# A change to a kernel

A Trainium2 kernel in Tile for eight cores. Each change is traced through the code before it is run; then its result is given, and at the end why.

## The inputs

From the reference program:

~~~python
D_MODEL = 1024
BATCH = 1
SEQ = 1024
DEPTH = 1
CHUNK = 64
D_MIX = D_MODEL
POOL_WIDTH = D_MIX // 2
POOL_WINDOWS = (2, 4, 8, 16)
POOL_GROUPS = len(POOL_WINDOWS)
POOL_CH = POOL_WIDTH // POOL_GROUPS
HEAD_DIM = 64
N_Q_HEADS = (D_MIX - POOL_WIDTH) // HEAD_DIM
N_KV_HEADS = 2
Q_PER_KV = N_Q_HEADS // N_KV_HEADS
WINDOW = 128
N_WIN_CHUNKS = WINDOW // CHUNK
D_FF = 4 * D_MODEL
Q_WIDTH = N_Q_HEADS * HEAD_DIM
KV_WIDTH = N_KV_HEADS * HEAD_DIM
IN_WIDTH = POOL_WIDTH + Q_WIDTH + 2 * KV_WIDTH
NORM_EPS = 1e-6
MASK_VALUE = -1e30
kernel_name = "hybrid_pool_swa_sink_alibi_trunk"
_drawn_inputs = setup_float32
def setup_float32(seed: int = 0) -> dict:
    key = jax.random.key(0)
    ks = jax.random.split(key, 12)
    f32 = jnp.float32
    x = jax.random.normal(ks[0], (BATCH, SEQ, D_MODEL), f32)
    norm1_g = 1.0 + 0.05 * jax.random.normal(ks[1], (DEPTH, D_MODEL), f32)
    w_in = jax.random.normal(ks[2], (DEPTH, D_MODEL, IN_WIDTH), f32) * D_MODEL ** -0.5
    pool_w = jax.random.normal(ks[3], (DEPTH, POOL_GROUPS, POOL_CH, POOL_CH), f32) * POOL_CH ** -0.5
    pool_scale = 1.0 + 0.1 * jax.random.normal(ks[4], (DEPTH, POOL_WIDTH), f32)
    q_norm_g = 1.0 + 0.05 * jax.random.normal(ks[5], (DEPTH, HEAD_DIM), f32)
    k_norm_g = 1.0 + 0.05 * jax.random.normal(ks[6], (DEPTH, HEAD_DIM), f32)
    sinks = 0.5 * jax.random.normal(ks[7], (DEPTH, N_Q_HEADS), f32)
    w_out = jax.random.normal(ks[8], (DEPTH, D_MIX, D_MODEL), f32) * D_MIX ** -0.5
    norm2_g = 1.0 + 0.05 * jax.random.normal(ks[9], (DEPTH, D_MODEL), f32)
    w_up = jax.random.normal(ks[10], (DEPTH, D_MODEL, D_FF), f32) * D_MODEL ** -0.5
    w_down = jax.random.normal(ks[11], (DEPTH, D_FF, D_MODEL), f32) * D_FF ** -0.5
    return {"x": x, "norm1_g": norm1_g, "w_in": w_in, "pool_w": pool_w,
            "pool_scale": pool_scale, "q_norm_g": q_norm_g, "k_norm_g": k_norm_g,
            "sinks": sinks, "w_out": w_out, "norm2_g": norm2_g,
            "w_up": w_up, "w_down": w_down}
def setup_float32(seed=0):
    import zlib
    import numpy as np
    out = dict(_drawn_inputs(seed))
    spreads = {}
    factors = {'q_norm_g': 7.525, 'k_norm_g': 7.373, 'sinks': 8.0}
    for name, (base, spread) in spreads.items():
        noise = np.random.default_rng([zlib.crc32(name.encode()), seed]).standard_normal(out[name].shape)
        drawn = base * np.exp(spread * noise) if base else spread * noise
        out[name] = __import__('jax').numpy.asarray(drawn.astype(out[name].dtype))
    for name, factor in factors.items():
        out[name] = (out[name] * factor).astype(out[name].dtype)
    return out
def setup_inputs():
    return {k: jnp.asarray(v).astype(jnp.bfloat16) for k, v in setup_float32(0).items()}
~~~

## The kernel

This version passes the check below. Lines that stand in the diff are not repeated here, as marked.

~~~python
import math
import ml_dtypes
import numpy as np
from concourse import bass, mybir
from concourse.libnrt import (
    PhysicalAddress,
    get_dma_mask_from_physical,
    logical_to_physical_core_id,
)
F32 = mybir.dt.float32
BF16 = mybir.dt.bfloat16
ACT = mybir.ActivationFunctionType
ALU = mybir.AluOpType
AX = mybir.AxisListType
POOL = mybir.EngineType.Pool
SP = mybir.EngineType.SP
PE = mybir.EngineType.PE
DVE = mybir.EngineType.DVE
ACTE = mybir.EngineType.Activation
P = 128
D = 1024
# ... lines 22 to 37 stand in the diff
    j = np.arange(128)
    dist = np.abs((i % 64)[:, None] + 64 - j[None, :]).astype(np.float32)
    tab = np.zeros((NCORES, ROWS, 8, 128), np.float32)
    for h in range(8):
# ... lines 42 to 48 stand in the diff
    for r in range(NCORES):
        for g, w in enumerate(WINDOWS):
            for t in range(128):
                tg = r * 128 + t
                cnt = min(tg + 1, w)
                for s in range(t - cnt + 1, t + 1):
                    if s >= 0:
                        own[r, s, g, t] += 1.0 / cnt
                    else:
                        halo[r, 64 + s, g, t] += 1.0 / cnt
                own[r, t, g, t] -= 1.0
    return (
        own.reshape(NCORES, 128, 512).astype(ml_dtypes.bfloat16),
        halo.reshape(NCORES, 64, 64).astype(ml_dtypes.bfloat16),
    )
def _route(arm, rank):
    first = arm.logical - arm.logical % 8
    phys = logical_to_physical_core_id(first + rank, arm.node_id_4, trn_type="TRN2")
    pa = PhysicalAddress.from_phys(phys)
    return pa, get_dma_mask_from_physical(arm.pa.phys, phys)
def kernel(tc, ins, outs):
    nc = tc.nc
    ident_d = nc.inline_tensor(np.eye(128, dtype=ml_dtypes.bfloat16), name="c_ident")
    bias_d = nc.inline_tensor(_bias_table(), name="c_bias")
    own_t, halo_t = _pool_tables()
    pown_d = nc.inline_tensor(own_t, name="c_pown")
    phalo_d = nc.inline_tensor(halo_t, name="c_phalo")
    with (
        tc.sbuf_pool(name="sb", bufs=1) as sb,
# ... lines 78 to 90 stand in the diff
def _body(tc, nc, ins, outs, cc, sb, wk, pp, h2p, part_r, gat, ident_d, bias_d, pown_d, phalo_d):
    out = outs[0]
# ... lines 93 to 100 stand in the diff
        return pp.tile([P, 512], F32, tag=f"b{b}", name=name)
    def bankh(b, name):
        return pp.tile([P, 1024], BF16, tag=f"b{b}", name=name)
    mm = nc.tensor.matmul
    tr = nc.tensor.transpose
    nc.scalar.preload_act_table_set("natural_log_exp_and_others")
# ... lines 107 to 116 stand in the diff
            if a <= k < b:
                return wqkv[i][:, k - a, :]
    def load_wqkv(i):
        a, b = kchunks[i]
        nc.sync.dma_start(wqkv[i][:], w_in_v[:, a:b, 512:1280])
    ident = st([P, P], BF16, "ident")
    nc.scalar.dma_start(ident[:], ident_d[:, :])
    g1 = st([P, KD], BF16, "g1")
    nc.scalar.dma_start(g1[:], ins["norm1_g"][0].rearrange("(p k) -> p k", k=KD))
    gqb = st([P, 2, 64], BF16, "gqb")
    nc.scalar.dma_start(gqb[:, 0, :], ins["q_norm_g"][0].partition_broadcast(P))
    nc.scalar.dma_start(gqb[:, 1, :], ins["k_norm_g"][0].partition_broadcast(P))
# ... lines 129 to 151 stand in the diff
    nc.sync.dma_start(phalo[:].rearrange("p g t -> p (g t)"), phalo_d[bass.ds(pid, 1), :, :].rearrange("o p f -> (o p) f"))
    poolw = st([P, 4, P], BF16, "poolw")
    nc.sync.dma_start(poolw[:], pool_w[0].rearrange("g c d -> c g d"))
    w_out_v = w_out[0].rearrange("(e p) d -> p e d", p=P)
# ... lines 156 to 171 stand in the diff
    for c in range(4):
        tp = bankh(1 + c, f"xtp{c}")
        tpv = tp[:, 0:384].rearrange("p (k s) -> p k s", s=192)
# ... lines 175 to 181 stand in the diff
            )
        else:
# ... lines 184 to 210 stand in the diff
        f = dict(start=k == 0, stop=k == KD - 1)
# ... lines 212 to 225 stand in the diff
            if w == 1:
# ... lines 227 to 285 stand in the diff
    qT = [st([P, 2, P], BF16, f"qT{a}") for a in range(2)]
    def q_tr(a):
        for t in range(2):
            o = 256 + 256 * a + 128 * t
            tr(tq[:, o : o + 128], qn[:, 2 * a + t].rearrange("p g d -> p (g d)"), ident[:])
    def s_mm(a):
        for t in range(2):
# ... lines 293 to 364 stand in the diff
                for e in range(2):
                    mm(
                        ov[64 * e : 64 * e + 64, 2 * g + a, 64 * n : 64 * n + 64],
                        v[:, n, 64 * g : 64 * g + 64],
                        pT[:, 4 * a + 2 * g + e, 64 * n : 64 * n + 64],
                        start=True,
                        stop=True,
# ... lines 372 to 448 stand in the diff
    def row_stats():
        for c in range(2):
            cs = slice(512 * c, 512 * c + 512)
            sq3 = wk.tile([P, 512], F32, name="sq3", tag="sq3")
            nc.scalar.activation(sq3[:], x1_ps[c][:], ACT.Square, accum_out=ss2[:, c : c + 1])
            nc.vector.tensor_copy(x1[:, cs], x1_ps[c][:])
        ms2 = st([P, 1], F32, "ms2")
# ... lines 456 to 503 stand in the diff
            pa, mask = _route(arm, 0)
            eng = [e for e in range(16) if mask >> e & 1][:8]
            m8 = sum(1 << e for e in eng)
            cc.remote_dma(gat[c][:, r, :], fin[:], remote_sem=s_g[c], pid=pa.pnc, routing_id=pa.rid, dma_engine_mask=m8)
            if r == 0:
                cc.wait_inc(s_g[c], 8 * NCORES, acquire=[gat[c][:]])
                nc.sync.dma_start(out[0].rearrange("(r p) d -> p r d", p=P)[:, :, cs], gat[c][:])
~~~

## The check

Each version is built for the chip and then run in the instruction-level simulator with its race detector on. The run must end, and the outputs must be finite and agree with the reference within bounds. A version can fail by a data race, a semaphore race, a deadlock, NaN or inf, wrong values, a read of memory that it has not written, or a refusal by the build. The simulator fills memory that was never written with NaN and refuses most reads of bytes that still belong to an earlier tile. Tile gives a tile its slot at its first write; tiles of one tag take their slots in the order in which the code first writes them, while other ready work may be reordered; a deadlock over slots is found when the kernel is built. The race detector takes semaphore waits and drains, with what follows from them, as order. Queue order serves between TensorE's matmuls and transposes, except in the row-tile case below; on another engine it does not order a compute instruction's write after an earlier compute instruction's read, whatever the distance. It also counts as data races, when nothing orders them, two engines on one PSUM bank and 32-partition quadrant, reads included; two matmuls from different row tiles of one tiling mode into one bank and quadrant; and two Pool instructions in which different Q7 cores both read or both write the same 16 partitions, the cores being counted from each operand's start partition. A wait on an engine's compute instruction covers its earlier compute instructions. Most reads of SBUF or PSUM bytes last written under another tensor's name are refused, padding included.

## Change 1, to the kernel above

~~~diff
--- before.py
+++ after.py
@@ -22,16 +22,18 @@
 KD = D // P
 NCORES = 8
 ROWS = 128
-FF = 2048
+FF = 1024
+NPART = 3
 NFB = FF // P
 WINDOWS = (2, 4, 8, 16)
 EPS = 1e-6
-CHUNKS = ((0, 320), (320, 320), (640, 256), (896, 128))
+KEYS = 129
+CHUNKS = ((0, 384), (384, 384), (768, 256))
 NCH = len(CHUNKS)
 def input_shard_spec():
     return {
-        "w_up": (None, None, "hbm"),
-        "w_down": (None, "hbm", None),
+        "w_up": (None, None, ("core_b", "hbm")),
+        "w_down": (None, ("core_b", "hbm"), None),
     }
 def _bias_table():
     i = np.arange(ROWS)
@@ -42,7 +44,9 @@
         tab[:, :, h, :] = -(2.0 ** (-(h + 1))) * dist
     tab[0, :64, :, :64] = -1e30
     tab = tab.reshape(NCORES, ROWS, 2, 2, 2, 128).transpose(0, 1, 3, 2, 4, 5)
-    return np.ascontiguousarray(tab).reshape(NCORES, ROWS, 1024).astype(ml_dtypes.bfloat16)
+    ext = np.zeros((NCORES, ROWS, 2, 2, 2, KEYS), np.float32)
+    ext[..., :128] = tab
+    return ext.reshape(NCORES, ROWS, 8 * KEYS).astype(ml_dtypes.bfloat16)
 def _pool_tables():
     own = np.zeros((NCORES, 128, 4, 128), np.float32)
     halo = np.zeros((NCORES, 64, 4, 16), np.float32)
@@ -78,13 +82,13 @@
         tc.sbuf_pool(name="work", bufs=2) as wk,
         tc.psum_pool(name="ps", bufs=1) as pp,
     ):
-        h2p = sb.tile([P, KD * ROWS], BF16, name="h2p")
-        part_r = sb.tile([P, D], BF16, name="part_r")
+        h2p = sb.tile([P, NPART, KD * ROWS], BF16, name="h2p")
+        part_r = [sb.tile([P, D], BF16, name=f"part_r{j}") for j in range(NPART)]
         gat = [sb.tile([P, NCORES, w], BF16, name=f"gat{c}") for c, (_, w) in enumerate(CHUNKS)]
         with tc.collective(
             replica_groups=[list(range(NCORES))],
-            shared_outs=[h2p[:], part_r[:]] + [g[:] for g in gat],
-            sems=2 + NCH,
+            shared_outs=[h2p[:]] + [p[:] for p in part_r] + [g[:] for g in gat],
+            sems=1 + NPART + NCH,
         ) as cc:
             with tc.manual_schedule(engines={PE, DVE, ACTE, SP}):
                 _body(tc, nc, ins, outs, cc, sb, wk, pp, h2p, part_r, gat, ident_d, bias_d, pown_d, phalo_d)
@@ -93,8 +97,9 @@
     x = ins["x"]
     w_in, pool_w, w_out = ins["w_in"], ins["pool_w"], ins["w_out"]
     w_up, w_down = ins["w_up"], ins["w_down"]
-    s_h2, s_part = cc.sems[0], cc.sems[1]
-    s_g = cc.sems[2:]
+    s_h2 = cc.sems[0]
+    s_part = cc.sems[1 : 1 + NPART]
+    s_g = cc.sems[1 + NPART :]
     def st(shape, dt, name):
         return sb.tile(shape, dt, name=name)
     def bank(b, name):
@@ -107,10 +112,12 @@
     warm = st([P, 512], BF16, "warm")
     nc.vector.memset(warm[:], 0.0)
     wps = bank(0, "wps")
-    for _ in range(9):
-        mm(wps[:], warm[:, 0:128], warm[:], start=True, stop=True)
+    def keep_warm(ps, n):
+        for _ in range(n):
+            mm(ps[:], warm[:, 0:128], warm[:], start=True, stop=True)
+    keep_warm(wps, 9)
     w_in_v = w_in[0].rearrange("(p k) e -> p k e", k=KD)
-    kchunks = ((0, 2), (2, 5), (5, 8))
+    kchunks = ((0, 3), (3, 6), (6, 8))
     wqkv = [st([P, b - a, 768], BF16, f"wqkv{i}") for i, (a, b) in enumerate(kchunks)]
     def wq(k):
         for i, (a, b) in enumerate(kchunks):
@@ -129,23 +136,21 @@
     load_wqkv(0)
     pid = nc.sync.partition_id()
     xw1 = st([P, D], BF16, "xw1")
-    xw0 = st([P, D], BF16, "xw0")
+    xw0 = st([64, D], BF16, "xw0")
     nc.sync.dma_start(xw1[:], x[0, bass.ds(pid * 128, 128), :])
-    nc.sync.dma_start(xw0[0:64], x[0, bass.ds((pid * 128 + 960) % 1024, 64), :])
+    nc.sync.dma_start(xw0[:], x[0, bass.ds((pid * 128 + 960) % 1024, 64), :])
     load_wqkv(1)
-    nc.sync.dma_start(xw0[64:128], x[0, bass.ds(pid * 128, 64), :])
     load_wqkv(2)
     sinkb = st([P, 8], BF16, "sinkb")
     nc.gpsimd.dma_start(sinkb[:], ins["sinks"][0].partition_broadcast(P))
-    rowp = st([4, P], BF16, "rowp")
-    nc.gpsimd.dma_start(rowp[:], ins["pool_scale"][0].rearrange("(g p) -> g p", p=P))
-    g2 = st([P, KD], BF16, "g2")
-    nc.gpsimd.dma_start(g2[:], ins["norm2_g"][0].rearrange("(p k) -> p k", k=KD))
-    bias = st([P, 1024], BF16, "bias")
+    rowp = st([12, P], BF16, "rowp")
+    nc.gpsimd.dma_start(rowp[0:4], ins["pool_scale"][0].rearrange("(g p) -> g p", p=P))
+    nc.gpsimd.dma_start(rowp[4:12], ins["norm2_g"][0].rearrange("(g p) -> g p", p=P))
+    wu = [st([P, 4, 512], BF16, f"wu{i}") for i in range(2)]
+    nc.sync.dma_start(wu[0][:], w_in_v[:, 0:4, 0:512])
+    bias = st([P, 8 * KEYS], BF16, "bias")
     nc.sync.dma_start(bias[:], bias_d[bass.ds(pid, 1), :, :].rearrange("o p f -> (o p) f"))
-    wu = [st([P, 4, 512], BF16, f"wu{i}") for i in range(2)]
-    for i in range(2):
-        nc.sync.dma_start(wu[i][:], w_in_v[:, 4 * i : 4 * i + 4, 0:512])
+    nc.sync.dma_start(wu[1][:], w_in_v[:, 4:8, 0:512])
     pown = st([P, 4, P], BF16, "pown")
     nc.sync.dma_start(pown[:].rearrange("p g t -> p (g t)"), pown_d[bass.ds(pid, 1), :, :].rearrange("o p f -> (o p) f"))
     phalo = st([64, 4, 16], BF16, "phalo")
@@ -156,16 +161,14 @@
     wo = [st([P, 4, D], BF16, f"wo{i}") for i in range(2)]
     for i in range(2):
         nc.sync.dma_start(wo[i][:], w_out_v[:, 4 * i : 4 * i + 4, :])
-    w_up_v = w_up[0].rearrange("(p k) f -> p k f", k=KD)
-    wup = [st([P, KD, 512], BF16, f"wup{i}") for i in range(4)]
+    w_up_v = w_up[0].rearrange("(k p) f -> p k f", p=P)
+    wup = [st([P, KD, 256], BF16, f"wup{i}") for i in range(4)]
     for i in range(4):
-        nc.sync.dma_start(wup[i][:], w_up_v[:, :, 512 * i : 512 * i + 512])
-    w_dn_v = w_down[0].rearrange("(f p) d -> p f d", p=P)
-    wdn = [st([P, 4, D], BF16, f"wdn{i}") for i in range(4)]
-    for i in range(4):
-        nc.sync.dma_start(wdn[i][:], w_dn_v[:, 4 * i : 4 * i + 4, :])
+        nc.sync.dma_start(wup[i][:], w_up_v[:, :, 256 * i : 256 * i + 256])
     g1f = st([P, KD], F32, "g1f")
     nc.vector.tensor_copy(g1f[:], g1[:])
+    identf = st([64, 64], F32, "identf")
+    nc.vector.tensor_copy(identf[:], ident[0:64, 0:64])
     xT = st([P, KD, 192], BF16, "xT")
     xw1v = xw1[:].rearrange("s (p k) -> s k p", k=KD)
     xw0v = xw0[:].rearrange("s (p k) -> s k p", k=KD)
@@ -175,7 +178,7 @@
         for kk in range(2):
             tr(tpv[:, kk, 64:192], xw1v[:, 2 * c + kk, :], ident[:])
         for kk in range(2):
-            tr(tpv[:, kk, 0:64], xw0v[0:64, 2 * c + kk, :], ident[0:64, 0:64])
+            tr(tpv[:, kk, 0:64], xw0v[:, 2 * c + kk, :], ident[0:64, 0:64])
         if c % 2 == 0:
             nc.vector.tensor_tensor(
                 xT[:, 2 * c : 2 * c + 2, :], tpv, g1f[:, 2 * c : 2 * c + 2].unsqueeze(2).to_broadcast([P, 2, 192]), ALU.mult
@@ -184,27 +187,13 @@
             for kk in range(2):
                 k = 2 * c + kk
                 nc.scalar.activation(xT[:, k, :], tpv[:, kk, :], ACT.Copy, scale=g1f[:, k : k + 1])
-    ssx = st([P, 2], F32, "ssx")
+    ssx = st([P, 1], F32, "ssx")
+    ssh = st([64, 1], F32, "ssh")
     sqs = wk.tile([P, D], F32, name="sqs", tag="sqs")
-    nc.scalar.activation(sqs[:], xw1[:], ACT.Square, accum_out=ssx[:, 1:2])
+    nc.scalar.activation(sqs[:], xw1[:], ACT.Square, accum_out=ssx[:])
     sqs2 = wk.tile([P, D], F32, name="sqs2", tag="sqs")
-    nc.scalar.activation(sqs2[:], xw0[:], ACT.Square, accum_out=ssx[:, 0:1])
-    varx = st([P, 2], F32, "varx")
-    nc.vector.tensor_scalar(varx[:], ssx[:], 1.0 / D, EPS, ALU.mult, ALU.add)
-    epst = st([P, 2], F32, "epst")
-    nc.vector.tensor_scalar(epst[:], varx[:], EPS, None, ALU.mult)
-    rsx = st([P, 2], F32, "rsx")
-    lnx = st([P, 2], F32, "lnx")
-    nc.scalar.activation(lnx[:], varx[:], ACT.Ln)
-    nc.scalar.activation(rsx[:], lnx[:], ACT.Exp, scale=-0.5)
-    gqk = st([P, 64], F32, "gqk")
-    nc.vector.scalar_tensor_tensor(gqk[:], gqb[:, 0, :], 1.0 / math.sqrt(64.0), gqb[:, 1, :], ALU.mult, ALU.mult)
-    sinkf = st([P, 2, 2, 2], F32, "sinkf")
-    nc.vector.tensor_copy(sinkf[:], sinkb[:].rearrange("p (g a t) -> p a g t", g=2, a=2))
-    nsink = st([P, 2, 2, 2], F32, "nsink")
-    nc.vector.tensor_scalar(nsink[:], sinkf[:], -1.0, None, ALU.mult)
-    g2f = st([P, KD], F32, "g2f")
-    nc.vector.tensor_copy(g2f[:], g2[:])
+    nc.scalar.activation(sqs2[0:64], xw0[:], ACT.Square, accum_out=ssh[:])
+    sx_ps = bank(0, "sx_ps")
     q_ps = bank(5, "q_ps")
     kv_ps = [bank(6 + W, f"kv_ps{W}") for W in range(2)]
     for k in range(KD):
@@ -212,14 +201,33 @@
         for W in range(2):
             mm(kv_ps[W][:, 0:256], xT[:, k, 64 * W : 64 * W + 128], wq(k)[:, 512:768], **f)
         mm(q_ps[:], xT[:, k, 64:192], wq(k)[:, 0:512], **f)
-    s_ps = [[None, None], [None, None]]
-    s_ps[0] = [bank(0, "sA0"), bank(4, "sA1")]
+        if k == 5:
+            mm(sx_ps[64:128, 0:1], identf[:], ssx[0:64, :], start=True, stop=True)
+    varx = st([P, 2], F32, "varx")
+    nc.vector.tensor_scalar(varx[:, 1:2], ssx[:], 1.0 / D, EPS, ALU.mult, ALU.add)
+    nc.vector.tensor_scalar(varx[0:64, 0:1], ssh[:], 1.0 / D, EPS, ALU.mult, ALU.add)
+    nc.vector.tensor_scalar(varx[64:128, 0:1], sx_ps[64:128, 0:1], 1.0 / D, EPS, ALU.mult, ALU.add)
+    eps8 = st([P, 8], F32, "eps8")
+    nc.vector.tensor_scalar(
+        eps8[:, 0:4].rearrange("p (w g) -> p w g", g=2), varx[:].unsqueeze(2).to_broadcast([P, 2, 2]), EPS, None, ALU.mult
+    )
+    nc.vector.tensor_scalar(eps8[:, 4:8], varx[:, 1:2].to_broadcast([P, 4]), EPS, None, ALU.mult)
+    rsx = st([P, 2], F32, "rsx")
+    lnx = st([P, 2], F32, "lnx")
+    nc.scalar.activation(lnx[:], varx[:], ACT.Ln)
+    nc.scalar.activation(rsx[:], lnx[:], ACT.Exp, scale=-0.5)
+    gqk = st([P, 64], F32, "gqk")
+    nc.vector.scalar_tensor_tensor(gqk[:], gqb[:, 0, :], 1.0 / math.sqrt(64.0), gqb[:, 1, :], ALU.mult, ALU.mult)
+    colps = bankh(4, "colps")
+    tr(colps[:, 0:12], rowp[:, :], ident[0:12, 0:12])
+    colp = st([P, 12], F32, "colp")
+    s_ps = [[bank(0, "sA0"), bank(4, "sA1")], None]
+    u1_ps = bank(1, "u1_ps")
+    u0_ps = bank(2, "u0_ps")
     def bias_mm(a):
         for g in range(2):
-            o = 512 * a + 256 * g
-            mm(s_ps[a][g][:, 0:256], ident[:], bias[:, o : o + 256], start=True, stop=False)
-    u1_ps = bank(1, "u1_ps")
-    u0_ps = bank(2, "u0_ps")
+            o = (4 * a + 2 * g) * KEYS
+            mm(s_ps[a][g][:, 0 : 2 * KEYS], ident[:], bias[:, o : o + 2 * KEYS], start=True, stop=False)
     def u_mm(w, k0, k1):
         for k in range(k0, k1):
             f = dict(start=k == 0, stop=k == KD - 1)
@@ -227,59 +235,48 @@
                 mm(u1_ps[:], xT[:, k, 64:192], wu[k // 4][:, k % 4, :], **f)
             else:
                 mm(u0_ps[0:64, :], xT[:, k, 0:64], wu[k // 4][:, k % 4, :], **f)
-    bias_mm(0)
-    u_mm(1, 0, 8)
-    ksq = st([P, 2, 2, 64], F32, "ksq")
+    sq8 = st([P, 8, 64], F32, "sq8")
+    sqB = st([P, 4, 64], F32, "sqB")
+    qsv = q_ps[:].rearrange("p (g a e) -> p a g e", g=2, a=2)
+    qv = q_ps[:].rearrange("p (g a t d) -> p a g t d", g=2, a=2, t=2)
     for W in range(2):
-        nc.scalar.activation(ksq[:, W].rearrange("p g d -> p (g d)"), kv_ps[W][:, 0:128], ACT.Square)
-    qv = q_ps[:].rearrange("p (g a t d) -> p a g t d", g=2, a=2, t=2)
-    qsq = [st([P, 2, 2, 64], F32, f"qsq{a}") for a in range(2)]
-    for a in range(2):
-        for g in range(2):
-            nc.scalar.activation(qsq[a][:, g], qv[:, a, g], ACT.Square)
-    kg = st([P, 2, 2, 64], F32, "kg")
-    ssk = st([P, 2, 2], F32, "ssk")
-    ssq = [st([P, 2, 2], F32, f"ssq{a}") for a in range(2)]
-    vark = st([P, 2, 2], F32, "vark")
-    varq = [st([P, 2, 2], F32, f"varq{a}") for a in range(2)]
-    rk = st([P, 2, 2], F32, "rk")
-    rq = [st([P, 2, 2], F32, f"rq{a}") for a in range(2)]
+        nc.scalar.activation(
+            sq8[:, 2 * W : 2 * W + 2, :].rearrange("p g d -> p (g d)"), kv_ps[W][:, 0:128], ACT.Square
+        )
+    nc.scalar.activation(
+        sq8[:, 4:8, :].rearrange("p (g t) d -> p g (t d)", g=2), qsv[:, 0], ACT.Square
+    )
+    nc.scalar.activation(sqB[:].rearrange("p (g t) d -> p g (t d)", g=2), qsv[:, 1], ACT.Square)
+    kg = st([P, 4, 64], F32, "kg")
     for W in range(2):
         nc.vector.tensor_tensor(
-            kg[:, W],
+            kg[:, 2 * W : 2 * W + 2],
             kv_ps[W][:, 0:128].rearrange("p (g d) -> p g d", d=64),
             gqk[:].unsqueeze(1).to_broadcast([P, 2, 64]),
             ALU.mult,
         )
-    nc.vector.reduce_sum(ssk[:], ksq[:], axis=AX.X)
-    for W in range(2):
-        nc.vector.tensor_scalar(vark[:, W], ssk[:, W], 1.0 / 64, epst[:, W : W + 1], ALU.mult, ALU.add)
-    nc.scalar.activation(vark[:], vark[:], ACT.Ln)
-    nc.scalar.activation(rk[:], vark[:], ACT.Exp, scale=-0.5)
-    for a in range(2):
-        nc.vector.reduce_sum(ssq[a][:], qsq[a][:], axis=AX.X)
-        nc.vector.tensor_scalar(varq[a][:], ssq[a][:], 1.0 / 64, epst[:, 1:2], ALU.mult, ALU.add)
-        nc.scalar.activation(varq[a][:], varq[a][:], ACT.Ln)
-        nc.scalar.activation(rq[a][:], varq[a][:], ACT.Exp, scale=-0.5)
-        if a == 0:
-            kn = st([P, 2, 2, 64], BF16, "kn")
-            nc.vector.tensor_tensor(
-                kn[:].rearrange("p w g d -> p (w g) d"),
-                kg[:].rearrange("p w g d -> p (w g) d"),
-                rk[:].rearrange("p w g -> p (w g)").unsqueeze(2).to_broadcast([P, 4, 64]),
-                ALU.mult,
-            )
+    nc.vector.tensor_copy(colp[:], colps[:, 0:12])
+    ss8, r8 = st([P, 8], F32, "ss8"), st([P, 8], F32, "r8")
+    ssB, rB = st([P, 4], F32, "ssB"), st([P, 4], F32, "rB")
+    nc.vector.reduce_sum(ss8[:], sq8[:], axis=AX.X)
+    nc.vector.scalar_tensor_tensor(ss8[:], ss8[:], 1.0 / 64, eps8[:], ALU.mult, ALU.add)
+    nc.scalar.activation(ss8[:], ss8[:], ACT.Ln)
+    nc.scalar.activation(r8[:], ss8[:], ACT.Exp, scale=-0.5)
+    nc.vector.reduce_sum(ssB[:], sqB[:], axis=AX.X)
+    nc.vector.scalar_tensor_tensor(ssB[:], ssB[:], 1.0 / 64, eps8[:, 4:8], ALU.mult, ALU.add)
+    nc.scalar.activation(ssB[:], ssB[:], ACT.Ln)
+    nc.scalar.activation(rB[:], ssB[:], ACT.Exp, scale=-0.5)
+    kn = st([P, 4, 64], BF16, "kn")
+    nc.vector.tensor_tensor(kn[:], kg[:], r8[:, 0:4].unsqueeze(2).to_broadcast([P, 4, 64]), ALU.mult)
     qn = st([P, 4, 2, 64], BF16, "qn")
     for a in range(2):
         for g in range(2):
+            rr = (r8[:, 4:8] if a == 0 else rB[:])[:, 2 * g : 2 * g + 2]
             nc.vector.tensor_tensor(
-                qn[:, 2 * a : 2 * a + 2, g, :],
-                qv[:, a, g],
-                rq[a][:, g].unsqueeze(2).to_broadcast([P, 2, 64]),
-                ALU.mult,
+                qn[:, 2 * a : 2 * a + 2, g, :], qv[:, a, g], rr.unsqueeze(2).to_broadcast([P, 2, 64]), ALU.mult
             )
     v = st([P, 2, 128], BF16, "v")
-    for W in range(2):
+    def v_evac(W):
         nc.scalar.activation(v[:, W, :], kv_ps[W][:, 128:256], ACT.Copy, scale=rsx[:, W : W + 1])
     tq = bankh(3, "tq")
     kT = st([P, 2, P], BF16, "kT")
@@ -293,72 +290,90 @@
             for g in range(2):
                 for n in range(2):
                     mm(
-                        s_ps[a][g][64 * n : 64 * n + 64, 128 * t : 128 * t + 128],
+                        s_ps[a][g][64 * n : 64 * n + 64, KEYS * t : KEYS * t + 128],
                         qT[a][64 * g : 64 * g + 64, t, 64 * n : 64 * n + 64],
                         kT[64 * g : 64 * g + 64, n, :],
                         start=False,
                         stop=t == 1,
                     )
+    u1 = st([P, 512], BF16, "u1")
+    u0 = st([64, 512], BF16, "u0")
+    u_mm(1, 0, 4)
+    u_mm(0, 0, 4)
     for W in range(2):
-        tr(tq[:, 128 * W : 128 * W + 128], kn[:, W].rearrange("p g d -> p (g d)"), ident[:])
+        tr(tq[:, 128 * W : 128 * W + 128], kn[:, 2 * W : 2 * W + 2].rearrange("p g d -> p (g d)"), ident[:])
+    v_evac(0)
+    nc.scalar.copy(kT[:].rearrange("p w j -> p (w j)"), tq[:, 0:256])
+    nc.vector.tensor_copy(
+        bias[:].rearrange("p (a g t j) -> p a g t j", a=2, g=2, j=KEYS)[:, :, :, :, 128],
+        sinkb[:].rearrange("p (g a t) -> p a g t", g=2, a=2),
+    )
+    bias_mm(0)
     q_tr(0)
-    nc.vector.tensor_copy(kT[:].rearrange("p w j -> p (w j)"), tq[:, 0:256])
     nc.scalar.copy(qT[0][:].rearrange("p t i -> p (t i)"), tq[:, 256:512])
-    u_mm(0, 0, 3)
     q_tr(1)
+    nc.vector.tensor_copy(qT[1][:].rearrange("p t i -> p (t i)"), tq[:, 512:768])
+    u_mm(1, 4, 6)
     s_mm(0)
-    nc.scalar.copy(qT[1][:].rearrange("p t i -> p (t i)"), tq[:, 512:768])
+    u_mm(1, 6, 8)
+    v_evac(1)
     s_ps[1] = [bank(5, "sB0"), bank(6, "sB1")]
     bias_mm(1)
     s_mm(1)
-    u_mm(0, 3, 8)
+    u_mm(0, 4, 8)
+    nc.scalar.activation(u1[:], u1_ps[:], ACT.Copy, scale=rsx[:, 1:2])
     def stat(name):
         return st([P, 2, 2, 2], F32, name)
-    mx, nm, se, den, rec = stat("mx"), stat("nm"), stat("se"), stat("den"), stat("rec")
-    pe = st([P, 8, 128], BF16, "pe")
+    nm, den, rec = stat("nm"), stat("den"), stat("rec")
+    pe = st([P, 8, KEYS + 1], BF16, "pe")
     pn = st([P, 8, 128], BF16, "pn")
     pT = st([P, 8, P], BF16, "pT")
     abT = st([P, 8, P], BF16, "abT")
-    u1 = st([P, 512], BF16, "u1")
-    u0 = st([64, 512], BF16, "u0")
-    def sm_max(a):
+    for a in range(2):
         for g in range(2):
-            nc.vector.reduce_max(mx[:, a, g], s_ps[a][g][:, 0:256].rearrange("p (t j) -> p t j", j=128), axis=AX.X)
-            nc.vector.scalar_tensor_tensor(nm[:, a, g], mx[:, a, g], -1.0, nsink[:, a, g], ALU.mult, ALU.min)
-        nc.vector.tensor_tensor(se[:, a], sinkf[:, a], nm[:, a], ALU.add)
-    def sm_exp(a):
-        for g in range(2):
+            nc.vector.reduce_max(
+                nm[:, a, g],
+                s_ps[a][g][:, 0 : 2 * KEYS].rearrange("p (t j) -> p t j", j=KEYS),
+                axis=AX.X,
+                negate=True,
+            )
             for t in range(2):
                 nc.scalar.activation(
-                    pe[:, 4 * a + 2 * g + t, :],
-                    s_ps[a][g][:, 128 * t : 128 * t + 128],
+                    pe[:, 4 * a + 2 * g + t, 0:KEYS],
+                    s_ps[a][g][:, KEYS * t : KEYS * t + KEYS],
                     ACT.Exp,
                     bias=nm[:, a, g, t : t + 1],
                     accum_out=den[:, a, g, t : t + 1],
                 )
-            if g == 0:
-                nc.scalar.activation(se[:, a], se[:, a], ACT.Exp)
+    nc.scalar.activation(u0[:], u0_ps[0:64, :], ACT.Copy, scale=rsx[0:64, 0:1])
     def sm_norm(a):
         for g in range(2):
-            nc.vector.tensor_tensor(den[:, a, g], den[:, a, g], se[:, a, g], ALU.add)
             nc.vector.reciprocal(rec[:, a, g], den[:, a, g])
             for t in range(2):
                 i = 4 * a + 2 * g + t
-                nc.vector.tensor_scalar(pn[:, i, :], pe[:, i, :], rec[:, a, g, t : t + 1], None, ALU.mult)
-    sm_max(0)
-    sm_exp(0)
-    sm_max(1)
-    sm_exp(1)
-    nc.vector.tensor_scalar(u1[:], u1_ps[:], rsx[:, 1:2], None, ALU.mult)
-    sm_norm(0)
-    nc.vector.tensor_scalar(u0[:], u0_ps[0:64, :], rsx[0:64, 0:1], None, ALU.mult)
+                nc.vector.tensor_scalar(pn[:, i, :], pe[:, i, 0:128], rec[:, a, g, t : t + 1], None, ALU.mult)
     pt_ps = bankh(7, "pt_ps")
-    o_ps = bank(3, "o_ps")
-    ov = o_ps[:].rearrange("p (b i) -> p b i", i=128)
-    ov2 = o_ps[:].rearrange("p (g a i) -> p a g i", g=2, a=2)
+    pl_ps = bank(3, "pl_ps")
+    x1_ps = [bank(1, "x1_ps0"), None]
     def p_tr(a):
         for i in range(4 * a, 4 * a + 4):
             tr(pt_ps[:, 128 * i : 128 * i + 128], pn[:, i, :], ident[:])
+    keep_warm(x1_ps[0], 8)
+    sm_norm(0)
+    p_tr(0)
+    nc.vector.tensor_copy(pT[:, 0:4, :].rearrange("p h i -> p (h i)"), pt_ps[:, 0:512])
+    for g in range(4):
+        gs = slice(128 * g, 128 * g + 128)
+        mm(pl_ps[:, gs], u1[:, gs], pown[:, g, :], start=True, stop=False)
+        mm(pl_ps[:, 128 * g : 128 * g + 16], u0[:, gs], phalo[:, g, :], start=False, stop=True)
+    pld = st([P, 4, P], BF16, "pld")
+    nc.scalar.copy(pld[:].rearrange("p g t -> p (g t)"), pl_ps[:])
+    x1_ps[1] = bank(2, "x1_ps1")
+    for c in range(2):
+        mm(x1_ps[c][:], ident[:], xw1[:, 512 * c : 512 * c + 512], start=True, stop=False)
+    o_ps = bank(0, "o_ps")
+    ov = o_ps[:].rearrange("p (b i) -> p b i", i=128)
+    ov2 = o_ps[:].rearrange("p (g a i) -> p a g i", g=2, a=2)
     def pv(a):
         for g in range(2):
             for n in range(2):
@@ -372,77 +387,67 @@
                     )
     def ab_b(a):
         return abT[:, 4:8, :].rearrange("p (g a) i -> p a g i", a=2)[:, a]
-    p_tr(0)
-    nc.vector.tensor_copy(pT[:, 0:4, :].rearrange("p h i -> p (h i)"), pt_ps[:, 0:512])
-    pl_ps = bank(4, "pl_ps")
-    for g in range(4):
-        gs = slice(128 * g, 128 * g + 128)
-        mm(pl_ps[:, gs], u1[:, gs], pown[:, g, :], start=True, stop=False)
-        mm(pl_ps[:, 128 * g : 128 * g + 16], u0[:, gs], phalo[:, g, :], start=False, stop=True)
-    pld = st([P, 4, P], BF16, "pld")
-    nc.scalar.copy(pld[:].rearrange("p g t -> p (g t)"), pl_ps[:])
+    def wo_mm(c, blocks):
+        for e in blocks:
+            mm(
+                x1_ps[c][:],
+                abT[:, e, :],
+                wo[e // 4][:, e % 4, 512 * c : 512 * c + 512],
+                start=False,
+                stop=e == 7,
+            )
     pv(0)
-    x1_ps = [bank(1 + c, f"x1_ps{c}") for c in range(2)]
-    colps = bankh(0, "colps")
-    tr(colps[:, 0:4], rowp[:, :], ident[0:4, 0:4])
-    colp = st([P, 4], F32, "colp")
-    nc.scalar.copy(colp[:], colps[:, 0:4])
-    for c in range(2):
-        mm(x1_ps[c][:], ident[:], xw1[:, 512 * c : 512 * c + 512], start=True, stop=False)
     sm_norm(1)
-    p_tr(1)
-    nc.vector.tensor_copy(pT[:, 4:6, :].rearrange("p h i -> p (h i)"), pt_ps[:, 512:768])
-    nc.scalar.copy(pT[:, 6:8, :].rearrange("p h i -> p (h i)"), pt_ps[:, 768:1024])
-    nc.vector.tensor_copy(ab_b(0), ov2[:, 0])
-    mix_ps = bank(6, "mix_ps")
+    mix_ps = bank(4, "mix_ps")
     for g in range(4):
         mm(mix_ps[:, 128 * g : 128 * g + 128], poolw[:, g, :], pld[:, g, :], start=True, stop=True)
-    def wo_mm(blocks):
-        for c in range(2):
-            for e in blocks:
-                mm(
-                    x1_ps[c][:],
-                    abT[:, e, :],
-                    wo[e // 4][:, e % 4, 512 * c : 512 * c + 512],
-                    start=False,
-                    stop=e == 7,
-                )
-    pv(1)
+    nc.vector.tensor_copy(ab_b(0), ov2[:, 0])
     for g in range(4):
         nc.scalar.activation(abT[:, g, :], mix_ps[:, 128 * g : 128 * g + 128], ACT.Copy, scale=colp[:, g : g + 1])
+    p_tr(1)
+    nc.vector.tensor_copy(pT[:, 4:8, :].rearrange("p h i -> p (h i)"), pt_ps[:, 512:1024])
+    for c in range(2):
+        wo_mm(c, (4, 6, 0))
+    pv(1)
     nc.vector.tensor_copy(ab_b(1), ov2[:, 1])
-    wo_mm((4, 6, 0, 1))
+    for c in range(2):
+        wo_mm(c, (1, 2, 3))
     x1b = st([P, D], BF16, "x1b")
     for c in range(2):
-        cs = slice(512 * c, 512 * c + 512)
-        for e in (2, 3, 5, 7):
-            mm(x1_ps[c][:], abT[:, e, :], wo[e // 4][:, e % 4, cs], start=False, stop=e == 7)
-        if c == 0:
-            nc.vector.tensor_copy(x1b[:, cs], x1_ps[c][:])
-        else:
-            nc.scalar.copy(x1b[:, 512:768], x1_ps[c][:, 0:256])
-            nc.vector.tensor_copy(x1b[:, 768:1024], x1_ps[c][:, 256:512])
+        wo_mm(c, (5, 7))
+        cs = 512 * c
+        nc.vector.tensor_copy(x1b[:, cs : cs + 256], x1_ps[c][:, 0:256])
+        nc.scalar.copy(x1b[:, cs + 256 : cs + 512], x1_ps[c][:, 256:512])
     h2o = st([P, KD * ROWS], BF16, "h2o")
     h2ov = h2o[:].rearrange("p (k t) -> p k t", t=ROWS)
-    x1bv = x1b[:].rearrange("s (p k) -> s k p", k=KD)
     for hf in range(4):
         t2 = bankh((3, 4, 0, 7)[hf], f"t2_{hf}")
         t2v = t2[:, 0:256].rearrange("p (k s) -> p k s", s=128)
         for kk in range(2):
-            tr(t2v[:, kk, :], x1bv[:, hf * 2 + kk, :], ident[:])
+            k = hf * 2 + kk
+            tr(t2v[:, kk, :], x1b[:, 128 * k : 128 * k + 128], ident[:])
         if hf % 2 == 0:
             nc.vector.tensor_tensor(
-                h2ov[:, 2 * hf : 2 * hf + 2, :], t2v, g2f[:, 2 * hf : 2 * hf + 2].unsqueeze(2).to_broadcast([P, 2, 128]), ALU.mult
+                h2ov[:, 2 * hf : 2 * hf + 2, :],
+                t2v,
+                colp[:, 4 + 2 * hf : 6 + 2 * hf].unsqueeze(2).to_broadcast([P, 2, 128]),
+                ALU.mult,
             )
         else:
             for kk in range(2):
                 k = 2 * hf + kk
-                nc.scalar.activation(h2ov[:, k, :], t2v[:, kk, :], ACT.Copy, scale=g2f[:, k : k + 1])
+                nc.scalar.activation(h2ov[:, k, :], t2v[:, kk, :], ACT.Copy, scale=colp[:, 4 + k : 5 + k])
+    w_dn_v = w_down[0].rearrange("(f p) d -> p f d", p=P)
+    wdn = [st([P, 4, D], BF16, f"wdn{i}") for i in range(2)]
+    for i in range(2):
+        nc.scalar.copy(wdn[i][0:1, 0, 0:2], h2o[0:1, 896:898])
+        nc.sync.dma_start(wdn[i][:], w_dn_v[:, 4 * i : 4 * i + 4, :])
     for arm in tc.SwitchCoreId([POOL], n=256):
         r = arm.logical % 8
-        pa, mask = _route(arm, r ^ 1)
-        cc.remote_dma(h2p[:], h2o[:], remote_sem=s_h2, pid=pa.pnc, routing_id=pa.rid, dma_engine_mask=mask)
-    cc.wait_inc(s_h2, 16, acquire=[h2p[:]])
+        for j in range(NPART):
+            pa, mask = _route(arm, r ^ (j + 1))
+            cc.remote_dma(h2p[:, j, :], h2o[:], remote_sem=s_h2, pid=pa.pnc, routing_id=pa.rid, dma_engine_mask=mask)
+    cc.wait_inc(s_h2, 16 * NPART, acquire=[h2p[:]])
     x1 = st([P, D], F32, "x1")
     ss2 = st([P, 2], F32, "ss2")
     r2 = st([P, 1], F32, "r2")
@@ -456,48 +461,75 @@
         nc.vector.tensor_tensor(ms2[:], ss2[:, 0:1], ss2[:, 1:2], ALU.add)
         nc.vector.tensor_scalar(ms2[:], ms2[:], 1.0 / D, EPS, ALU.mult, ALU.add)
         nc.vector.reciprocal(r2[:], ms2[:])
-    hid = [st([P, NFB, ROWS], BF16, f"hid{i}") for i in range(2)]
-    hb = (5, 6, 7, 0, 3, 4, 5, 6)
-    for i, src in enumerate((h2o, h2p)):
-        sv = src[:].rearrange("p (k t) -> p k t", t=ROWS)
-        for fg in range(4):
-            hp = bank(hb[4 * i + fg], f"hp{i}_{fg}")
-            for fi in range(4):
-                for k in range(KD):
-                    mm(
-                        hp[:, 128 * fi : 128 * fi + 128],
-                        wup[fg][:, k, 128 * fi : 128 * fi + 128],
-                        sv[:, k, :],
-                        start=k == 0,
-                        stop=k == KD - 1,
-                    )
-            rl = wk.tile([P, 512], BF16, name="rl", tag="rl")
-            nc.scalar.activation(rl[:], hp[:], ACT.Relu)
-            nc.vector.scalar_tensor_tensor(
-                hid[i][:, 4 * fg : 4 * fg + 4, :].rearrange("p f t -> p (f t)"), hp[:], 0.0, rl[:], ALU.max, ALU.mult
-            )
-            if i == 0 and fg == 0:
-                row_stats()
-    part_s = st([P, D], BF16, "part_s")
-    for c in range(2):
-        cs = slice(512 * c, 512 * c + 512)
-        yp = bank(1 + c, f"yp{c}")
-        for f in range(NFB):
-            mm(yp[:], hid[1][:, f, :], wdn[f // 4][:, f % 4, cs], start=f == 0, stop=f == NFB - 1)
-        nc.scalar.copy(part_s[:, cs], yp[:])
-    for arm in tc.SwitchCoreId([POOL], n=256):
-        r = arm.logical % 8
-        pa, mask = _route(arm, r ^ 1)
-        cc.remote_dma(part_r[:], part_s[:], remote_sem=s_part, pid=pa.pnc, routing_id=pa.rid, dma_engine_mask=mask)
-    cc.wait_inc(s_part, 16, acquire=[part_r[:]])
+    def relu2(dst, ps, n):
+        rl = wk.tile([P, 512], BF16, name="rl", tag="rl")
+        nc.scalar.activation(rl[:, 0:n], ps, ACT.Relu)
+        nc.vector.scalar_tensor_tensor(dst, ps, 0.0, rl[:, 0:n], ALU.max, ALU.mult)
+    hido = st([P, NFB, ROWS], BF16, "hido")
+    h2v = h2o[:].rearrange("p (k t) -> p k t", t=ROWS)
+    for fg in range(4):
+        hp = bank((5, 6, 3, 4)[fg], f"hp_{fg}")
+        for fi in range(2):
+            for k in range(KD):
+                mm(
+                    hp[:, 128 * fi : 128 * fi + 128],
+                    wup[fg][:, k, 128 * fi : 128 * fi + 128],
+                    h2v[:, k, :],
+                    start=k == 0,
+                    stop=k == KD - 1,
+                )
+        relu2(hido[:, 2 * fg : 2 * fg + 2, :].rearrange("p f t -> p (f t)"), hp[:, 0:256], 256)
+        if fg == 0:
+            row_stats()
+    hidp = st([P, NFB, NPART * ROWS], BF16, "hidp")
+    hpv = h2p[:].rearrange("p j (k t) -> p k j t", t=ROWS)
+    for f in range(NFB):
+        hp = bank((0, 7, 1, 2, 5, 6, 3, 4)[f], f"hq_{f}")
+        for k in range(KD):
+            mm(
+                hp[:, 0 : NPART * ROWS].rearrange("p (j t) -> p j t", t=ROWS),
+                wup[f // 2][:, k, 128 * (f % 2) : 128 * (f % 2) + 128],
+                hpv[:, k],
+                start=k == 0,
+                stop=k == KD - 1,
+            )
+        relu2(hidp[:, f, :], hp[:, 0 : NPART * ROWS], NPART * ROWS)
+    pb = iter((0, 7, 1, 2, 5, 6))
+    for j in range(NPART):
+        part_s = st([P, D], BF16, f"part_s{j}")
+        for c in range(2):
+            cs = slice(512 * c, 512 * c + 512)
+            yp = bank(next(pb), f"yp{j}_{c}")
+            for f in range(NFB):
+                mm(
+                    yp[:],
+                    hidp[:, f, 128 * j : 128 * j + 128],
+                    wdn[f // 4][:, f % 4, cs],
+                    start=f == 0,
+                    stop=f == NFB - 1,
+                )
+            if c == 0:
+                nc.scalar.copy(part_s[:, cs], yp[:])
+            else:
+                nc.scalar.copy(part_s[:, 512:768], yp[:, 0:256])
+                nc.vector.tensor_copy(part_s[:, 768:1024], yp[:, 256:512])
+        for arm in tc.SwitchCoreId([POOL], n=256):
+            r = arm.logical % 8
+            pa, mask = _route(arm, r ^ (j + 1))
+            cc.remote_dma(
+                part_r[j][:], part_s[:], remote_sem=s_part[j], pid=pa.pnc, routing_id=pa.rid, dma_engine_mask=mask
+            )
+        cc.wait_inc(s_part[j], 16, acquire=[part_r[j][:]])
     base = st([P, D], F32, "base")
-    nc.vector.scalar_tensor_tensor(base[:], part_r[:], r2[:, 0:1], x1[:], ALU.mult, ALU.add)
+    nc.vector.scalar_tensor_tensor(base[:], part_r[0][:], r2[:, 0:1], x1[:], ALU.mult, ALU.add)
+    nc.vector.scalar_tensor_tensor(base[:], part_r[1][:], r2[:, 0:1], base[:], ALU.mult, ALU.add)
     for c, (c0, cw) in enumerate(CHUNKS):
         cs = slice(c0, c0 + cw)
         fin = st([P, cw], BF16, f"fin{c}")
-        yo = bank((7, 0, 3, 4)[c], f"yo{c}")
+        yo = bank((3, 4, 0)[c], f"yo{c}")
         for f in range(NFB):
-            mm(yo[:, 0:cw], hid[0][:, f, :], wdn[f // 4][:, f % 4, cs], start=f == 0, stop=f == NFB - 1)
+            mm(yo[:, 0:cw], hido[:, f, :], wdn[f // 4][:, f % 4, cs], start=f == 0, stop=f == NFB - 1)
+        nc.vector.scalar_tensor_tensor(base[:, cs], part_r[2][:, cs], r2[:, 0:1], base[:, cs], ALU.mult, ALU.add)
         nc.vector.scalar_tensor_tensor(fin[:], yo[:, 0:cw], r2[:, 0:1], base[:, cs], ALU.mult, ALU.add)
         for arm in tc.SwitchCoreId([POOL, SP], n=256):
             r = arm.logical % 8
~~~

### Trace

1. Hunks in order.
 - Constants: FF 1024, NPART 3, KEYS 129, three CHUNKS; weights are sharded over `("core_b","hbm")`. The bias table gains column 128.
 - Collective: `h2p` becomes [P,3,1024], there are three `part_r`, and 1+3+3 = 7 semaphores.
 - Loads: `kchunks` is regrouped, `xw0` is 64 rows, `rowp` has 12 rows, `wup` is 4×[8,256], and the early `wdn` loads go.
 - Statistics: `ssh`, `identf` and `sx_ps` (bank 0) are new, then `varx`, `eps8`, `colps` (bank 4).
 - Q/K norm: `sq8`, `sqB`, `r8`, `rB`, with `v_evac` split.
 - Softmax: the sink becomes key 128.
 - Middle: `pl_ps` is bank 3, `o_ps` bank 0, `mix_ps` bank 4, and `keep_warm` writes bank 1.
 - MLP: `hido`, `hidp`, three partial exchanges, three final chunks.

2. Do the norm statistics reach every row? `ssx` holds own tokens 0..127 and `ssh` the 64 halo tokens. Window 0 needs the halo in rows 0..63 and own tokens 0..63 in rows 64..127. `mm(sx_ps[64:128, 0:1], identf[:], ssx[0:64, :]...)` has K=64, M=64, N=1 and puts ssx[i] at partition 64+i. `varx[0:64,0]`, `varx[64:128,0]` and `varx[:,1]` cover all of `varx` before the Ln. The operands are both fp32, and the matmul's bank 0 is distinct from the open groups in 5, 6 and 7, so its start flag clears no live bits. The Trainium skill says a start clears only the bank it writes.

3. Bank 0 order: `wps`, `sx_ps`, `sA0`, `o_ps`, `t2_2`, `hq_0`, `yp0_0`, `yo2`. `sx_ps` is read on VectorE before `bias_mm(0)` is issued. PE's k=5 matmul needs `identf` (before the xT work on VectorE) and `ssx` (after the xT work on ScalarE); neither depends on q or kv. No cycle arises.

4. Bank 4: `xtp3`, `colps`, `sA1`, `mix_ps`, `t2_1`, `hp_3`, `hq_7`, `yo1`. `tr(colps[:, 0:12], rowp[:, :], ident[0:12, 0:12])` reads 12 partitions, all written by two DMAs (0:4, 4:12). The copy to `colp` follows `kg`, which needs only `kv_ps` and `gqk`. `bias_mm(0)` on PE can wait for that copy because nothing ahead of it on VectorE needs scores. The 12-wide bf16 transpose is even and contiguous.

5. Normaliser indices: `sq8` 0..3 is (W,g), 4..7 is (g,t) for a=0; `sqB` is a=1. `eps8[:,0:4]` repeats varx[:,W] over g, and 4..7 uses varx[:,1]. At W=1, g=0 the index is 2, and `r8[:, 0:4]` scales `kg` row 2. For a=1, g=1, `rB[:, 2:4]` is used. These agree with `qv[:, a, g]`.

6. Sink as a key. `ext[..., :128] = tab` leaves column 128 zero; after the DMA, VectorE copies `sinkb` (g a t, reordered to a g t) into j=128. Both the DMA and this copy precede `bias_mm(0)` in code, under tile `bias`, so each is tracked. For a=1, g=1 the slice starts at 6·129 = 774 and ends at 1032, the tile's end. In PSUM the width is 258 fp32, 1032 of 2048 bytes. `s_mm` adds at 0..127 and 129..256; columns 128 and 257 keep the sink. Could a start clear the accumulated bits? Only `bias_mm` starts, once per bank, so the later adds find set bits. The maximum, Exp and `accum_out` span 129 entries, so `den` already includes the sink, and pn takes only 0:128. `pe` stride 130 holds 129. Every entry is written before reading.

7. Shared-bank reads and row tiles. `s_mm` row tile 64g goes to its own bank `s_ps[a][g]`. `tq` in bank 3: PE writes kn, ScalarE copies kT, PE `q_tr(0)`, ScalarE copies qT[0], PE `q_tr(1)`, VectorE copies qT[1]; these are code-ordered accesses of one tile, which gives each a wait. `sB0` and `sB1` replace `q_ps` and `kv_ps[0]` after `qn` and `v_evac(0)`; `kv_ps[1]` in bank 7 is freed by `v_evac(1)` before `pt_ps`.

8. Middle part. `keep_warm(x1_ps[0], 8)` takes bank 1 after u1's evacuation, already issued on ScalarE. Its zeros are overwritten by the ident matmul with start. `x1_ps[1]` waits for u0's evacuation after the Exps, which need only completed scores. Contributions are (4,6,0), (1,2,3), (5,7): all eight once, with stop at 7. `ov2[:, 0]` is read before `pv(1)` writes the bank. Split evacuations of `x1_ps[c]` by two engines read one tile's bank, and same-tile bank tracking orders them.

9. MLP layout. h2 block k is now model columns 128k..128k+127, matching `"(k p) f -> p k f"` and `colp[:, 4 + k]` = norm2_g[128k+p]. `hido` block 2fg+fi and `wup[fg]` correspond; f=7 uses wup[3], offset 128. The peer matmul width is 3·128 = 384. `wdn` is first touched by ScalarE at two elements, then fully overwritten by its DMA, an ordered write after write on the same tile; the SP queue has nothing needed earlier behind it.

10. Exchanges. Core r sends h2o to r^1, r^2, r^3 at slots 0, 1, 2; since xor is symmetric, slot j holds r^(j+1)'s tokens. The one wait is 48, the total of all increments if each sends 16, so no subset can satisfy it. Do r^2 and r^3 have 16-engine masks? The gather cuts its mask to eight, which shows that increments follow mask size; the body of `get_dma_mask_from_physical` is not printed, so this remains open. Partial j goes to `part_r[j]` with its own semaphore and wait 16. Pool does send j then wait j on every core, and the partner's send j precedes its own wait j, so no cycle exists.

11. Are four distinct weight shards held by r, r^1, r^2, r^3? FF=1024 is a quarter of 4096, and the added axis is the natural factor of two; the mesh mapping is not printed.

12. Final sum. `base` takes part 0 and part 1 over all columns, then part 2 per chunk; the chunks 384+384+256 = 1024 each enter once. The `yo` widths fit a bank, and banks 3, 4, 0 were released by relu2 or the `part_s` copies. Space shrinks: wup and wdn fall from 64 to 32 KiB against smaller additions.

13. No certain fault appears. The riskiest new access is the read of `h2p` after three remote writes, closed by `cc.wait_inc(s_h2, 16 * NPART, acquire=[h2p[:]])` provided the new routes have 16 engines; a smaller mask would hang. A pass is expected.

Verdict before the run: it passes the check (chance of passing: 77 in 100).

### Result

The version passed the check.

## Why change 1 passed

A near version deadlocked:

~~~text
concourse.bass_interp.DeadlockException: Deadlock detected!
Tile sA1_259 (needed by I-311, InstMatmult from kernel.py::230) is waiting for a slot of tag 'b4' of pool 'ps' (bufs=1); all of that tag's slots are held by colps_255.
If the tiles on a line above must be live at the same time, raise bufs= for their tag or give some of them another tag.
Core 0, ins I-312, InstMatmult from kernel.py::286 deadlocked waiting for instruction I-311, InstMatmult from kernel.py::230 to start in instruction I-312
Core 0, ins I-313, InstMatmult from kernel.py::286 deadlocked waiting for instruction I-312, InstMatmult from kernel.py::286 to start in instruction I-313
[cut]
~~~

From that version to this one:

~~~diff
--- before.py
+++ after.py
@@ -256,4 +256,5 @@
             ALU.mult,
         )
+    nc.vector.tensor_copy(colp[:], colps[:, 0:12])
     ss8, r8 = st([P, 8], F32, "ss8"), st([P, 8], F32, "r8")
     ssB, rB = st([P, 4], F32, "ssB"), st([P, 4], F32, "rB")
@@ -313,5 +314,4 @@
     q_tr(1)
     nc.vector.tensor_copy(qT[1][:].rearrange("p t i -> p (t i)"), tq[:, 512:768])
-    nc.vector.tensor_copy(colp[:], colps[:, 0:12])
     u_mm(1, 4, 6)
     s_mm(0)
~~~

The riskiest spot is the slot of tag `b4`. `sA1`, first written by the second matmul of `bias_mm(0)`, can start only after the last read of `colps`, the bank's previous tile. That read is `nc.vector.tensor_copy(colp[:], colps[:, 0:12])`. Here it stands after `kg` and before `reduce_sum(ss8...)`. What it and the VectorE work ahead of it need from TensorE (the transposes of `xw1` and `xw0`, the `sx_ps` matmul, the K/V projection, the transpose into `colps`) is issued before `bias_mm(0)`, so the slot always frees.

In the near version the same copy came after the copy of `qT[1]`, which reads what `q_tr(1)` writes into `tq`. `q_tr(1)` is queued on TensorE behind `bias_mm(0)`, so a cycle closes: I-311 waits for `colps_255`'s slot, the releasing copy waits behind the `qT[1]` copy, and that waits for transposes behind I-311. The message names `sA1_259`, tag `b4` and `colps_255`, and shows I-312 and I-313, which by their line and the queue order are the `q_tr(0)` transposes, stuck behind I-311. It does not name the VectorE copies; their place comes from the code.

The deciding rule is from the message and the code: with `bufs=1`, a tile waits until the tag's earlier tile is released, while TensorE and VectorE, both listed in `tc.manual_schedule`, keep the written order. The near version gave no program. The simulator pass settles nothing about the chip.

The trace in hindsight. The forecast was right. Step 4 decided it: it listed bank 4's order `colps`, `sA1` and placed the `colp` copy after `kg`, with nothing ahead of it on VectorE that needs scores. That reason is too narrow: in the near version nothing ahead of the copy needs scores either, and what counts is that nothing ahead of it needs TensorE work queued behind `bias_mm(0)`, such as `q_tr(1)`.

Step 10 is false in "Pool does send j then wait j on every core": by default `cc.wait_inc` executes nothing and holds no engine; later accesses of the `acquire=` buffers wait.

Step 10 left the route masks open and step 11 the weight mesh; both rested on unprinted definitions. The pass settles both for this run: the count of 48 was met and the values agreed. Step 13 ranked the `h2p` read as riskiest and did not return to bank 4.

To carry over. When a change gives a `bufs=1` PSUM tag a new short-lived tile, check that its evacuation is not queued behind an instruction waiting for TensorE work issued after the tag's next tile is first written.
